# A change to a kernel

A Trainium2 kernel in raw Bass. Each change is traced through the code before it is run; then its result is given, and at the end why.

## The inputs

From the reference program:

~~~python
D_MODEL = 1024
BATCH = 1
SEQ = 1024
DEPTH = 1
GRID_W = 64
CTX_LEN = 256
M_HEADS = 8
M_HEAD_DIM = D_MODEL // M_HEADS
M_WIDTH = M_HEADS * M_HEAD_DIM
CHUNK = 128
SC_WIDTH = D_MODEL
FF_HIDDEN = ((8 * D_MODEL // 3 + 127) // 128) * 128
EPS = 1e-6
M_INIT = -1e30
N_GATES = 4 * M_HEADS
OFF_Q = 0
OFF_K = M_WIDTH
OFF_V = 2 * M_WIDTH
OFF_G = 3 * M_WIDTH
OFF_O = OFF_G + N_GATES
OFF_SB = OFF_O + M_WIDTH
OFF_SC = OFF_SB + SC_WIDTH
OFF_SX = OFF_SC + SC_WIDTH
OFF_MG = OFF_SX + SC_WIDTH
IN_COLS = OFF_MG + 2 * D_MODEL
CTX_COLS = OFF_O
kernel_name = "hybrid_mlstm_shortconv_convffn_prefix_block"
_drawn_inputs = setup_inputs
def setup_inputs(seed: int = 0) -> dict:
    key = jax.random.key(seed)
    ks = jax.random.split(key, 24)
    f32 = jnp.float32
    def nrm(k, shape, s):
        return jax.random.normal(k, shape, f32) * s
    L = DEPTH
    fb = jnp.linspace(3.0, 6.0, M_HEADS, dtype=f32)
    gk = jax.random.split(ks[11], 4)
    gate_b = jnp.concatenate([nrm(gk[0], (L, M_HEADS), 0.1),
                              fb + nrm(gk[1], (L, M_HEADS), 0.1),
                              nrm(gk[2], (L, M_HEADS), 0.1),
                              fb + nrm(gk[3], (L, M_HEADS), 0.1)], axis=-1)
    return {
        "x": nrm(ks[0], (BATCH, SEQ, D_MODEL), 1.0),
        "c": nrm(ks[1], (BATCH, D_MODEL), 1.0),
        "ctx": nrm(ks[2], (BATCH, CTX_LEN, D_MODEL), 1.0),
        "c_ctx": nrm(ks[3], (D_MODEL,), 1.0),
        "ada_w": nrm(ks[4], (L, D_MODEL, 6 * D_MODEL), 0.5 * D_MODEL ** -0.5),
        "ada_b": nrm(ks[5], (L, 6 * D_MODEL), 0.01),
        "norm1_g": 1.0 + nrm(ks[6], (L, D_MODEL), 0.02),
        "norm2_g": 1.0 + nrm(ks[7], (L, D_MODEL), 0.02),
        "w_in": nrm(ks[8], (L, D_MODEL, IN_COLS), D_MODEL ** -0.5),
        "qk_conv_w": nrm(ks[9], (L, 3, 2 * M_WIDTH), 3 ** -0.5),
        "qk_conv_b": nrm(ks[10], (L, 2 * M_WIDTH), 0.01),
        "gate_b": gate_b,
        "mnorm_g": 1.0 + nrm(ks[12], (L, M_WIDTH), 0.02),
        "w_m_out": nrm(ks[13], (L, M_WIDTH, D_MODEL), M_WIDTH ** -0.5),
        "sc_conv_w": nrm(ks[14], (L, 3, SC_WIDTH), 3 ** -0.5),
        "sc_conv_b": nrm(ks[15], (L, SC_WIDTH), 0.01),
        "w_c_out": nrm(ks[16], (L, SC_WIDTH, D_MODEL), SC_WIDTH ** -0.5),
        "w_o": nrm(ks[17], (L, D_MODEL, D_MODEL), D_MODEL ** -0.5),
        "w_up": nrm(ks[18], (L, D_MODEL, 2 * FF_HIDDEN), D_MODEL ** -0.5),
        "ff_conv_w": nrm(ks[19], (L, 3, 3, FF_HIDDEN), 1.0 / 3.0),
        "ff_conv_b": nrm(ks[20], (L, FF_HIDDEN), 0.01),
        "w_down": nrm(ks[21], (L, FF_HIDDEN, D_MODEL), FF_HIDDEN ** -0.5),
        "final_g": 1.0 + nrm(ks[22], (D_MODEL,), 0.02),
    }
def setup_inputs(seed=0):
    import zlib
    import numpy as np
    out = dict(_drawn_inputs(seed))
    spreads = {}
    factors = {'ctx': 52.84,
     'c_ctx': 32.984,
     'ada_b': 4.43,
     'norm1_g': 7.344,
     'norm2_g': 64.0,
     'qk_conv_b': 200.0,
     'mnorm_g': 200.0,
     'sc_conv_b': 200.0,
     'ff_conv_b': 200.0,
     'final_g': 23.738,
     'qk_conv_w': 8.0,
     'gate_b': 8.0,
     'w_m_out': 4.477}
    for name, (base, spread) in spreads.items():
        noise = np.random.default_rng([zlib.crc32(name.encode()), seed]).standard_normal(out[name].shape)
        drawn = base * np.exp(spread * noise) if base else spread * noise
        out[name] = __import__('jax').numpy.asarray(drawn.astype(out[name].dtype))
    for name, factor in factors.items():
        out[name] = (out[name] * factor).astype(out[name].dtype)
    return out
~~~

## The kernel

This version passes the check below. Parts that the changes do not touch are left out, as marked.

~~~python
from contextlib import ExitStack
import concourse.bass as bass
from concourse import mybir
F32 = mybir.dt.float32
F32R = mybir.dt.float32r
ALU = mybir.AluOpType
ACT = mybir.ActivationFunctionType
AX_X = mybir.AxisListType.X
P = 128
D = 1024
KT = D // P
T = 1024
TC = 256
TA = TC + T
HALF = 512
H = 8
CH = 128
NC = TA // CH
NCC = TC // CH
# ... lines 20 to 23 left out
AC = 256
NAL = 6 * D // AC
NAL1 = 2 * D // AC
NAS = 5
PASS = 4
JP = PASS * AC // P
FF = 2816
# ... lines 31 to 40 left out
ADA_B, N1G, N2G, MNG, SCB, SCW = 0, 48, 56, 64, 72, 80
QKW, QKB, FFB, FFW = 128, 176, 192, 256
PAR_ROWS = (SCW + 3 * KT, FFB + FF // P - 128, 128, 9 * (FF // P) - 128)
B_CTX, B_S, B_T, B_G, B_O = 2, 3, 5, 6, 7
B_KV = (B_T, B_G, B_O, B_T, B_G)
N_SETUP = 18
N_PAR = 11
# ... lines 48 to 52 left out
N_GATE = 0
# ... lines 54 to 60 left out
def at(count):
    return count + 1
class Tile:
    def __init__(self, base, per=0, i=0, down=0):
        self.slot = base % 2
        self.n = base + per * i if per else base
        self.nth = base // 2 + (per // 2) * i if per else base // 2
        self.base, self.per, self.i, self.down = base, per, i, down
        self.p = self.n - down
    def ahead(self, k):
        return Tile(self.base + k, self.per, self.i, self.down)
class Chain:
    def __init__(self, eng, sem):
        self.eng, self.sem, self.count, self.i, self.first = eng, sem, 0, None, 0
    def step(self, ins):
        ins.then_inc(self.sem, 1)
        self.count += 1
        self.eng.wait_ge(self.sem, self.value())
# ... lines 79 to 88 left out
def layer(nc, x, c, ctx, c_ctx, ada_w, ada_b, norm1_g, norm2_g, w_in, qk_conv_w, qk_conv_b, gate_b,
# ... lines 90 to 99 left out
    adw = rows(ada_w[0])
# ... lines 101 to 104 left out
    with ctx_:
# ... lines 106 to 115 left out
        op_hi = keep("op_hi", [P, KT, T], F32R)
        op_lo = keep("op_lo", [P, KT, T], F32R)
        w_raw = keep("w_raw", [P, 2, KT, P])
        w_hi = keep("w_hi", [P, 2, KT, P], F32R)
        w_lo = keep("w_lo", [P, 2, KT, P], F32R)
        ident = keep("ident", [P, P])
        ones = keep("ones", [P, P])
        par = keep("par", [P, 4 * P])
        mod = keep("mod", [P, 48, 2])
        gain = keep("gain", [P, 3, KT])
# ... lines 126 to 131 left out
        cs = keep("cs", [P, KT, 2])
        st2 = keep("st2", [P, 2, NL])
        st3 = keep("st3", [P, 24])
        ctx_hi, ctx_lo, cols, late, early, *above = scoped(
            ("ctx_hi", [P, KT, TC], F32R), ("ctx_lo", [P, KT, TC], F32R),
            ("cols", [P, 3, NC, 2, H], F32),
            ("late", [P, P], F32), ("early", [P, P], F32),
            ("raw", [P, T + TC + 8], F32),
            ("conv", [P, TA], F32), ("q_t", [P, T], F32), ("og", [P, T], F32), ("k_t", [P, TA], F32),
            ("v_t", [P, TA], F32),
            ("m_bc", [P, 2, T], F32), ("a_bc", [P, 2, TA], F32), ("k_tok", [P, NC, P], F32),
            ("v_tok", [P, NC, VW], F32), ("wgt", [P, NL, CH], F32), ("pt", [P, NL, CH], F32),
            ("qs", [P, 2, T], F32), ("vw", [P, NC, VW], F32), ("state", [P, 2, NC - 1, VW], F32),
            ("h_tok", [P, NL, P], F32), ("tiny", [P, 96], F32), ("h_tmp", [P, 3, P], F32))
        (raw, conv, q_t, og, k_t, v_t, m_bc, a_bc, k_tok, v_tok, wgt, pt, qs, vw, state, h_tok, tiny, h_tmp) = above
        LOW = 2 * KT * TC
        SHARED = LOW + 3 * NC * 2 * H + 2 * P
        HEADS = SHARED + (T + TC + 8) + 3 * TA + 2 * T
# ... lines 150 to 156 stand in the diff
                            ("acc", [P, PASS, AC], F32))
        (br_hi01, br_lo01, res, gth, mtmp, b_raw, br_hi27, br_lo27) = scoped(
            ("br_hi01", [P, 2, T], F32R), ("br_lo01", [P, 2, T], F32R),
            ("res", [P, KT, T], F32),
            ("gth", [P, 2, T], F32), ("mtmp", [P, T], F32), ("b_raw", [P, 2, T], F32),
            ("br_hi27", [P, KT - 2, T], F32R), ("br_lo27", [P, KT - 2, T], F32R))
        _, sq, sqsum, u_t, x_j = scoped(("below_sq", [P, LOW + KT * T], F32), ("sq", [P, T], F32),
                                        ("sqsum", [P, T], F32), ("u_t", [P, 2, HALF], F32),
                                        ("x_j", [P, 2, NL, P], F32))
        _, hid_hi, hid_lo, u_h = scoped(("below_hid", [P, LOW + KT * T], F32), ("hid_hi", [P, KT, T], F32R),
                                        ("hid_lo", [P, KT, T], F32R), ("u_h", [P, 2, HALF], F32))
        a_pad, cv, gv, diag = scoped(("a_pad", [P, ROWS + 2, GRID + 2], F32), ("cv", [P, T], F32),
                                     ("gv", [P, T], F32), ("diag", [P, NL // 2, P], F32))
        o_out, gbc, junk = scoped(("o_out", [P, 2, D], F32), ("gbc", [P, D], F32), ("junk", [P, D], F32))
        ps = ctx_.enter_context(nc.psum_tensor("ps", [P, 8, 512], F32))
        cond_in, par_in, gb_in, gb_out = sem("cond_in"), sem("par_in"), sem("gb_in"), sem("rows_out")
        x_loaded = [sem(f"x_loaded{b}") for b in range(3)]
        ada_in, late_in = [sem(f"ada_in{b}") for b in range(NAS)], [sem(f"late_in{b}") for b in range(2)]
        raw_in = [sem(f"raw_in{b}") for b in range(2)]
# ... lines 176 to 181 left out
        par_turned, par_ready = csem("par_turned"), csem("par_ready")
        cond_turned, cond_ready = csem("cond_turned"), csem("cond_ready")
        mod_done, mod_ready = csem("mod_done"), csem("mod_ready")
        sumsq, rms = csem("sumsq"), csem("rms")
        x_scaled, x_turned, x_mod = csem("x_scaled"), csem("x_turned"), csem("x_mod")
        act_hi, act_lo = csem("act_hi"), csem("act_lo")
        hi_ready, lo_ready = csem("hi_ready"), csem("lo_ready")
        full = [csem(f"full{b}") for b in range(2)]
        drained = [csem(f"drained{b}") for b in range(2)]
        ctx_full, ctx_drained = csem("ctx_full"), csem("ctx_drained")
# ... lines 192 to 202 left out
        mrow_ready, mod_turned, acc_ready = csem("mrow_ready"), csem("mod_turned"), csem("acc_ready")
# ... lines 204 to 214 left out
        op = [(op_hi[:, k, :], op_lo[:, k, :]) for k in range(KT)]
        ctx_op = [(ctx_hi[:, k, :], ctx_lo[:, k, :]) for k in range(KT)]
        br = [(br_hi01[:, k, :], br_lo01[:, k, :]) for k in range(2)] + \
             [(br_hi27[:, k, :], br_lo27[:, k, :]) for k in range(KT - 2)]
        hid = [(hid_hi[:, k, :], hid_lo[:, k, :]) for k in range(KT)]
        def products(dst, t, src, sl, ks, first, last, ready=None):
            for k in ks:
                if ready is not None:
                    nc.tensor.wait_ge(act_lo, at(ready + k + 1))
                hi, lo = src[k]
                for w, a in ((w_hi, hi), (w_hi, lo), (w_lo, hi)):
                    ins = nc.tensor.matmul(dst, w[:, t.slot, k, :], a[:, sl],
                                           start=(k == first and w is w_hi and a is hi),
# ... lines 228 to 233 stand in the diff
                pe.wait_ge(hi_ready, at(t.n + 1))
                pe.wait_ge(lo_ready, at(t.n + 1))
            def half_tile(t, half, between=None, src=op, ready=None):
                if half == 0:
                    weights(t)
                pe.wait_ge(drained[half], at(t.n))
                products(ps[:, half, :], t, src, HALVES[half], range(KT // 2), 0, KT - 1, ready)
                if between:
                    between()
                products(ps[:, half, :], t, src, HALVES[half], range(KT // 2, KT), 0, KT - 1,
                         ready).then_inc(full[half], 1)
            def ctx_tile(t, nth):
                weights(t)
                pe.wait_ge(ctx_drained, at(nth))
                products(ps[:, B_CTX, 0:TC], t, ctx_op, slice(0, TC), range(KT), 0, KT - 1).then_inc(ctx_full, 1)
            pe.wait_ge(setup, at(2))
# ... lines 250 to 296 stand in the diff
                    ctx_tile(t, k)
                for half in range(2):
                    half_tile(t, half)
            for q in range(3):
                pe.wait_ge(row_v if q == 0 else row_a, at(ROW_U if q == 0 else (ROW_WK if q == 1 else ROW_EM)))
                pe.wait_ge(row_cols, at(q))
                for ch in range(NC):
                    ins = nc.tensor.transpose(ps[:, B_S + ch // 8, (ch % 8) * 64:(ch % 8) * 64 + 64],
                                              (g_i, g_e, g_s)[q][:, ch * P:(ch + 1) * P], ident[0:64, 0:64])
                ins.then_inc(row_turned, 1)
            def turn_kv(g, j):
# ... lines 308 to 317 left out
                src = ((k_t, 2), (k_t, 6), (v_t, 2), (v_t, 6), (None, 0))[j]
                for q in range(4):
                    if j < 4:
                        a = src[0][:, (src[1] + q) * P:(src[1] + q + 1) * P]
# ... lines 322 to 396 left out
            def late_modulation(p):
# ... lines 398 to 401 left out
                ins.then_inc(mod_done, 1)
# ... lines 403 to 466 left out
            for size in GROUPS:
# ... lines 468 to 473 left out
                def down(t):
# ... lines 475 to 479 left out
                    for half in range(2):
                        products(ps[:, half, :], t, hid, HALVES[half], (size - 1,), 0,
                                 size - 1).then_inc(full[half], 1)
# ... lines 483 to 487 left out
            for l in range(NL):
# ... lines 489 to 493 left out
                for k in range(KT):
                    ins = nc.tensor.transpose(ps[:, 2 * (l % 4) + k // 4, (k % 4) * P:(k % 4 + 1) * P],
                                              res[:, k, l * P:(l + 1) * P], ident[:, :])
                ins.then_inc(f_turned, 1)
        @block.scalar
        def _(act):
            def hi_split(t):
                act.wait_ge(raw_in[t.slot], 16 * (t.nth + 1) + (48 if t.slot == 0 else 0))
                act.wait_ge(full[1], at(t.n - 1))
                nc.scalar.copy(w_hi[:, t.slot], w_raw[:, t.slot]).then_inc(hi_ready, 1)
            act.wait_ge(cond_turned, at(1))
            for v in range(2):
                nc.scalar.activation(cs[:, :, v], ps[:, 0, v * KT:(v + 1) * KT], ACT.Silu).then_inc(cond_ready, 1)
            for b in range(3):
# ... lines 508 to 534 stand in the diff
                act.wait_ge(act_lo, at(3 * KT))
                nc.scalar.copy(g_i[:, lo:lo + n], ps[0:64, src, 0:n])
                nc.scalar.copy(g_f[:, lo:lo + n], ps[64:128, src, 0:n]).then_inc(d, 1)
            hi_split(Tile(2))
            act.wait_ge(row_v, at(ROW_ABS))
            nc.scalar.activation(g_e[:, :], g_e[:, :], ACT.Exp).then_inc(row_a, 1)
            act.wait_ge(row_a, at(ROW_EXP))
            nc.scalar.activation(g_s[:, :], g_e[:, :], ACT.Ln, bias=1.0).then_inc(row_a, 1)
            def drain_half(i, k, half, dst, waits=()):
                n = N_HEAD + 4 * i + k
                act.wait_ge(full[half], at(n + 1))
                for s, c in waits:
                    act.wait_ge(s, at(c))
                nc.scalar.copy(dst, ps[:, half, :]).then_inc(drained[half], 1)
            def drain_ctx(i, k, dst, waits=()):
                act.wait_ge(ctx_full, at(2 * i + k + 1))
                for s, c in waits:
                    act.wait_ge(s, at(c))
                nc.scalar.copy(dst, ps[:, B_CTX, 0:TC]).then_inc(ctx_drained, 1)
            def o_half(i, half):
                act.wait_ge(full[half], at(N_HEAD + 4 * i + 4))
                act.wait_ge(k_ready, at(i + 1))
                nc.scalar.activation(conv[:, half * HALF:(half + 1) * HALF], ps[:, half, :], ACT.Tanh,
                                     scale=0.5).then_inc(drained[half], 1)
            def tanh_q(i):
# ... lines 560 to 562 left out
                nc.scalar.activation(q_t[:, :], conv[:, TC:TA], ACT.Tanh, scale=0.5).then_inc(tanh_ready, 1)
            def tanh_k(i):
# ... lines 565 to 567 left out
                nc.scalar.activation(k_t[:, :], conv[:, :], ACT.Tanh, scale=0.5).then_inc(tanh_ready, 1)
            def q_half(i, half):
                drain_half(i, 0, half, raw[:, 1 + half * HALF:1 + (half + 1) * HALF], ((conv_ready, 2 * i),))
            def k_half(i, half):
                drain_half(i, 1, half, raw[:, 1 + half * HALF:1 + (half + 1) * HALF], ((conv_ready, 2 * i + 1),))
            def k_ctx(i):
                drain_ctx(i, 1, raw[:, T + 3:T + 3 + TC], ((conv_ready, 2 * i),))
            def v_half(i, half):
                drain_half(i, 2, half, v_t[:, TC + half * HALF:TC + (half + 1) * HALF], ((turned, 5 * i),))
            def v_ctx(i):
                drain_ctx(i, 2, v_t[:, 0:TC], ((turned, 5 * i),))
            def kv_tokens(g, j):
# ... lines 580 to 585 left out
                src = ps[:, B_KV[j], :].rearrange("p (c n) -> p c n", n=P)
                if j < 2:
                    nc.scalar.copy(k_tok[:, NCC + 4 * j:NCC + 4 * j + 4, :], src).then_inc(tok_ready, 1)
                elif j < 4:
                    nc.scalar.copy(v_tok[:, NCC + 4 * j - 8:NCC + 4 * j - 4, 0:P], src).then_inc(tok_ready, 1)
                else:
                    nc.scalar.copy(k_tok[:, 0:NCC, :], src[:, 0:NCC, :])
                    nc.scalar.copy(v_tok[:, 0:NCC, 0:P], src[:, NCC:2 * NCC, :]).then_inc(tok_ready, 1)
            def exp_weights(g, d):
                act.wait_ge(expo_ready, at(2 * g + d + 1))
                nc.scalar.activation(wgt[:, :, :], wgt[:, :, :], ACT.Exp, scale=-1.0).then_inc(wexp_ready, 1)
# ... lines 597 to 614 left out
            for row, need, scale in ((g_f, ROW_AX, 1.0), (g_e, ROW_WX, 1.0), (g_s, ROW_EX, -1.0)):
                act.wait_ge(row_v, at(need))
                nc.scalar.activation(row[:, :], row[:, :], ACT.Exp, scale=scale).then_inc(row_a, 1)
# ... lines 618 to 627 left out
            def c_half(half, n):
                act.wait_ge(full[half], at(n + 1))
                act.wait_ge(drained[1], at(n - 1))
                nc.scalar.copy(q_t[:, half * HALF:(half + 1) * HALF], ps[:, half, :]).then_inc(drained[half], 1)
            def conv_tile(k, i=0):
                return Tile(N_CONV + k, 6, i)
            def z_part(hi_tile, n):
                act.wait_ge(drained[0], at(n + 1))
                act.wait_ge(drained[1], at(n + 1))
                nc.scalar.copy(hi_tile, k_t[:, 0:T]).then_inc(z_hi_ready, 1)
# ... lines 638 to 657 left out
            def gate_half(t, slot, half):
                act.wait_ge(full[half], at(t.n + 1))
                act.wait_ge(drained[half], at(t.n))
                nc.scalar.activation(gth[:, slot, HALVES[half]], ps[:, half, :], ACT.Tanh,
                                     scale=0.5).then_inc(drained[half], 1)
            def branch_hi(k):
                act.wait_ge(br_in[k % 2], 16 * (k // 2 + 1))
                nc.scalar.copy(br[k][0], b_raw[:, k % 2, :]).then_inc(br_hi_ready, 1)
            for stage, base in enumerate((N_MIX_C, N_MIX_M)):
                if stage:
                    act.wait_ge(full[1], at(N_MIX_M))
# ... lines 669 to 687 left out
            act.wait_ge(full[1], at(N_MIX_M + 2 * KT - 2))
            def merged(j):
                act.wait_ge(mix_ready, at(2 * j + 2))
                nc.scalar.mul(op_hi[:, j, :], res[:, j, :], 0.5).then_inc(act_hi, 1)
# ... lines 692 to 698 left out
            def residual(j):
                act.wait_ge(xj_turned, at(j + 1))
                act.wait_ge(act_lo, at(4 * KT))
                nc.scalar.copy(res[:, ds(j, 1), :].rearrange("p a (b n) -> p (a b) n", n=HALF),
                               ps[:, B_S:B_S + 2, :]).then_inc(xres_ready, 1)
# ... lines 704 to 707 left out
            def second_norm():
                act.wait_ge(pad_ready, at(1))
                for half, sl in enumerate(HALVES):
                    for k in range(KT):
                        t = KT * half + k
                        act.wait_ge(ut_ready, at(t + 1))
                        if t >= 2:
                            act.wait_ge(act_lo, at(4 * KT + t - 1))
                        nc.scalar.activation(u_h[:, k % 2, :], u_t[:, k % 2, :], ACT.Identity,
                                             scale=gain[:, 2, k:k + 1],
                                             bias=mod[:, 3 * KT + k, 0:1]).then_inc(uh_ready, 1)
                        act.wait_ge(uh_ready, at(t + 1))
                        nc.scalar.copy(op_hi[:, k, sl], u_h[:, k % 2, :]).then_inc(act_hi, 1)
                        if (half, k) == (1, 2):
                            a_half(Tile(N_FFN), 0, 0)
            def a_half(t, f, half):
                act.wait_ge(full[half], at(t.n + 1))
# ... lines 725 to 728 left out
            def hidden_tile(n, i, f, first_half=0):
# ... lines 730 to 733 left out
                for half in range(2):
                    act.wait_ge(full[half], at(tg.n + 1))
                    act.wait_ge(ul_ready, at(f))
                    nc.scalar.copy(gv[:, HALVES[half]], ps[:, half, :]).then_inc(drained[half], 1)
# ... lines 738 to 741 left out
                act.wait_ge(full[1], at(n))
                nc.scalar.copy(hid_hi[:, ds(i, 1), :], gv[:, :]).then_inc(uh_ready, 1)
            n, done = N_FFN, 0
            second_norm()
            for group, size in enumerate(GROUPS):
# ... lines 747 to 763 left out
        def _(dve):
            vec = nc.vector
            chain = Chain(dve, v_step)
            def lo_split(t):
                dve.wait_ge(hi_ready, at(t.n + 1))
                vec.tensor_tensor(w_lo[:, t.slot], w_raw[:, t.slot], w_hi[:, t.slot].bitcast(F32),
                                  ALU.subtract).then_inc(lo_ready, 1)
            def scale_tokens(b):
                dve.wait_ge(rms, at(b + 1))
# ... lines 773 to 811 stand in the diff
                dve.wait_ge(row_v, at(rows_done[0]))
            rows_done = [0]
            F, B = slice(0, 32), slice(32, 64)
            dve.wait_ge(ctx_drained, at(1))
            dve.wait_ge(drained[0], at(1))
            dve.wait_ge(drained[1], at(1))
            dve.wait_ge(gb_in, 64)
            row(vec.tensor_scalar(g_f[:, :], g_f[:, :], gbias[:, 1:2], None, ALU.add))
            row(vec.scalar_tensor_tensor(out=g_e[:, :], in0=g_f[:, :], scalar=-1.0, in1=g_f[:, :],
                                         op0=ALU.mult, op1=ALU.min))
            lo_split(Tile(2))
            dve.wait_ge(row_a, at(ROW_EXP))
            row(vec.tensor_scalar(g_b[:, :], g_e[:, :], 1.0, None, ALU.add))
            row(vec.scalar_tensor_tensor(out=g_b[:, :], in0=g_b[:, :], scalar=-1.0, in1=g_e[:, :],
                                         op0=ALU.add, op1=ALU.subtract))
# ... lines 827 to 829 left out
            row(vec.tensor_tensor(g_s[:, :], g_s[:, :], g_b[:, :], ALU.subtract))
            row(vec.scalar_tensor_tensor(out=g_f[:, :], in0=g_f[:, :], scalar=0.0, in1=g_s[:, :],
                                         op0=ALU.min, op1=ALU.subtract))
            def row_sums():
# ... lines 834 to 836 left out
                row(vec.scalar_tensor_tensor(out=g_i[:, :], in0=g_i[:, :], scalar=gbias[:, 0:1], in1=g_b[:, :],
                                             op0=ALU.add, op1=ALU.subtract))
# ... lines 839 to 866 left out
            def conv3(src, dst, n, w, b, last):
# ... lines 868 to 872 left out
                ins = vec.scalar_tensor_tensor(out=dst, in0=src[:, 2:2 + n], scalar=w(2), in1=dst,
                                               op0=ALU.mult, op1=ALU.add)
                ins.then_inc(conv_ready, 1) if last else chain.step(ins)
# ... lines 876 to 939 left out
            def carry(g, d, j):
                dve.wait_ge(g_full, at(6 * g + 3 * d + j + 1))
                dve.wait_ge(o_full, at(6 * g))
                for q in range(3):
# ... lines 944 to 947 left out
                    else:
                        ch = SCAN[d][k]
                        end = ch * CH + (CH - 1 if d == 0 else 0)
                        ins = vec.scalar_tensor_tensor(out=state[:, d, k, :], in0=state[:, d, k - 1, :],
# ... lines 952 to 1005 left out
            for q in range(3):
                dve.wait_ge(row_turned, at(q + 1))
                src = ps[:, B_S:B_S + 2, :].rearrange("p b n -> p (b n)")[:, 0:64 * NC].rearrange(
                    "p (c d h) -> p c d h", d=2, h=32)[:, :, :, 0:H]
                vec.tensor_copy(cols[:, q], src).then_inc(row_cols, 1)
# ... lines 1011 to 1027 left out
            def c_times_x(half, n):
                dve.wait_ge(full[half], at(n + 1))
# ... lines 1030 to 1032 left out
            def sc_conv(j, n):
# ... lines 1034 to 1036 left out
                dst = conv[:, TC:TA]
# ... lines 1038 to 1041 left out
            def times_b(j, half, n):
                dve.wait_ge(full[half], at(n + 1))
# ... lines 1044 to 1046 left out
            def z_low(tiles, j, k):
                hi, lo = (a[:, ds(k, 1), :].rearrange("p a n -> p (a n)") for a in tiles)
                dve.wait_ge(z_hi_ready, at(j + 1))
                vec.tensor_tensor(lo, k_t[:, 0:T], hi.bitcast(F32), ALU.subtract).then_inc(br_lo_ready, 1)
            def mac(p, q):
                dve.wait_ge(late_in[q % 2], 16 * (PASS // 2) * p + 16 * (q // 2 + 1))
                if q == 0:
                    dve.wait_ge(mod_done, at(NAL1 + p))
                for k in range(KT):
                    if k == 0:
                        ins = vec.tensor_scalar(acc[:, q, :], aw[:, q % 2, k, :], cs[:, k, 0:1], None, ALU.mult)
                    else:
                        ins = vec.scalar_tensor_tensor(out=acc[:, q, :], in0=aw[:, q % 2, k, :], scalar=cs[:, k, 0:1],
# ... lines 1060 to 1063 left out
            def late_modulation(p):
                dve.wait_ge(mod_done, at(NAL1 + 1 + p))
                vec.tensor_tensor(mod[:, ds(JP * p + 2 * KT, JP), 0], ps[:, B_G, 0:JP],
                                  par[:, ds(JP * p + (ADA_B + 2 * KT), JP)], ALU.add).then_inc(mod_read, 1)
# ... lines 1068 to 1093 left out
            def mixed(stage, j, t, slot):
                for half, sl in enumerate(HALVES):
                    dve.wait_ge(full[half], at(t.n + 1))
                    dve.wait_ge(drained[half], at(t.n))
                    dst = res[:, ds(j, 1), sl].rearrange("p a n -> p (a n)")
# ... lines 1099 to 1102 left out
                    if stage:
                        dve.wait_ge(drained[half], at(t.n + 1))
                        vec.tensor_tensor(dst, dst, mtmp[:, sl], ALU.add).then_inc(mix_ready, 1)
            def branch_lo(k):
                dve.wait_ge(br_hi_ready, at(k + 1))
                vec.tensor_tensor(br[k][1], b_raw[:, k % 2, :], br[k][0].bitcast(F32),
                                  ALU.subtract).then_inc(br_lo_ready, 1)
            def merged(j):
                dve.wait_ge(act_hi, at(3 * KT // 2 + j + 1))
                vec.scalar_tensor_tensor(out=op_lo[:, j, :], in0=res[:, j, :], scalar=0.5,
                                         in1=op_hi[:, j, :].bitcast(F32), op0=ALU.mult,
                                         op1=ALU.subtract).then_inc(act_lo, 1)
            for stage, base in enumerate((N_MIX_C, N_MIX_M)):
                for k in range(2):
# ... lines 1117 to 1119 left out
                    lo_split(Tile(base + k + 2))
                if not stage:
                    late_modulation(KT // 2 - 1)
                    dve.wait_ge(mod_read, at(KT // 2))
                    vec.scalar_tensor_tensor(out=gain[:, 2, :], in0=mod[:, 4 * KT:5 * KT, 0], scalar=1.0,
                                             in1=par[:, N2G:N2G + KT], op0=ALU.add, op1=ALU.mult).then_inc(mod_ready, 1)
                with dve.Fori(0, KT // 2 - 1) as i:
                    for k in range(2):
                        t = Tile(base + 2 * k + 2, 4, i)
                        mixed(stage, 2 * i + k, t, k)
                        lo_split(t.ahead(2))
                        lo_split(t.ahead(3))
                if stage:
                    for j in range(4):
                        merged(j)
                mixed(stage, KT - 2, Tile(base + 2 * KT - 2), 0)
                lo_split(Tile(base + 2 * KT))
                if stage:
                    for j in range(4, KT - 1):
                        merged(j)
# ... lines 1140 to 1146 stand in the diff
                dve.wait_ge(stat_done, at(half + 1))
                vec.tensor_scalar(st2[:, 0, part], ps[:, B_O, part], 1.0 / D, EPS, ALU.mult,
                                  ALU.add).then_inc(n2_sum, 1)
            def factors(half):
                part = slice(4 * half, 4 * half + 4)
                dve.wait_ge(n2_rms, at(half + 1))
                if half:
                    dve.wait_ge(factor_spread, at(1))
                vec.tensor_tensor(diag[:, :, :], ident[:, :].unsqueeze(1).broadcast_to([P, 4, P]),
                                  st2[:, 1, part].unsqueeze(2).broadcast_to([P, 4, P]),
                                  ALU.mult).then_inc(n2_ready, 1)
            def added(i, last=False):
                for k in range(2):
                    t = Tile(N_WO + k, 2, i)
                    dve.wait_ge(xres_ready, at(2 * i + k + 1))
                    for half, sl in enumerate(HALVES):
                        dve.wait_ge(full[half], at(t.n + 1))
                        dst = res[:, ds(2 * i + k, 1), sl].rearrange("p a n -> p (a n)")
                        vec.scalar_tensor_tensor(out=dst, in0=ps[:, half, :], scalar=mod[:, ds(2 * i + (2 * KT + k), 1), 0],
                                                 in1=dst, op0=ALU.mult, op1=ALU.add).then_inc(drained[half], 1)
                        dve.wait_ge(drained[half], at(t.n + 1))
                        chain.step(vec.tensor_tensor(sq[:, sl], dst, dst, ALU.mult))
                        vec.tensor_tensor(sqsum[:, sl], sqsum[:, sl], sq[:, sl], ALU.add).then_inc(sqsum_ready, 1)
# ... lines 1170 to 1185 left out
            def low(half, k):
                dve.wait_ge(act_hi, at(3 * KT // 2 + KT + KT * half + k + 1))
                vec.tensor_tensor(op_lo[:, k, HALVES[half]], u_h[:, k % 2, :], op_hi[:, k, HALVES[half]].bitcast(F32),
                                  ALU.subtract).then_inc(act_lo, 1)
# ... lines 1190 to 1205 left out
            for group, size in enumerate(GROUPS):
                with dve.Fori(0, size) as i:
# ... lines 1208 to 1216 left out
                    for tap in (0, 1, 2, 3, 5, 6, 7, 8):
                        r, w = tap // 3, tap % 3
                        ins = vec.scalar_tensor_tensor(out=out3, in0=a_pad[:, r:r + ROWS, w:w + GRID],
# ... lines 1220 to 1230 left out
                    vec.tensor_tensor(hid_lo[:, ds(i, 1), :].rearrange("p a n -> p (a n)"), gv[:, :],
                                      hid_hi[:, ds(i, 1), :].rearrange("p a n -> p (a n)").bitcast(F32),
                                      ALU.subtract).then_inc(ul_ready, 1)
# ... lines 1234 to 1236 left out
                def down(j, t, more):
                    for half in range(2):
                        dve.wait_ge(full[half], at(t.n + 1))
                        dst = res[:, ds(j, 1), half * HALF:(half + 1) * HALF].rearrange("p a n -> p (a n)")
                        vec.scalar_tensor_tensor(out=dst, in0=ps[:, half, :], scalar=mod[:, ds(j + 5 * KT, 1), 0],
                                                 in1=dst, op0=ALU.mult, op1=ALU.add).then_inc(drained[half], 1)
# ... lines 1243 to 1262 left out
        def _(pool):
# ... lines 1264 to 1274 left out
            for b in range(3):
                src = ctx_tok if b == 2 else x_tok[:, 4 * b:4 * b + 4, :]
                gp.dma_start(x_in[:, 4 * b:4 * b + (NCC if b == 2 else 4), :], src).then_inc(x_loaded[b], 16)
# ... lines 1278 to 1286 left out
            def inverse_root(src, tmp, dst, scale, n, count):
                gp.tensor_scalar(tmp, src, scale, EPS, ALU.mult, ALU.add).then_inc(p_step, 1)
                pool.wait_ge(p_step, at(count))
                return gp.tensor_tensor(dst, tmp, power[:, 0:n], ALU.pow)
            for b in range(3):
                n = 4 if b < 2 else NCC
                pool.wait_ge(sumsq, at(4 * b + n))
                inverse_root(*(stat[:, q, 4 * b:4 * b + n] for q in range(3)), 1.0 / D, n, b + 1).then_inc(rms, 1)
            pool.wait_ge(act_lo, at(3 * KT))
# ... lines 1296 to 1309 left out
            def broadcast_rows(g):
                for d in range(2):
                    gp.dma_start(m_bc[:, d, :], m_rows[d, ds(g, 1), TC:TA].broadcast_to([P, T])).then_inc(bc_in, 16)
                    gp.dma_start(a_bc[:, d, :], a_rows[d, ds(g, 1), :].broadcast_to([P, TA])).then_inc(bc_in, 16)
# ... lines 1314 to 1346 left out
            pool.wait_ge(mod_done, at(NAL1 + KT // 2))
# ... lines 1348 to 1358 left out
            for half in range(2):
                part = slice(4 * half, 4 * half + 4)
# ... lines 1361 to 1363 left out
            gp.dma_start(gbc[:, :], final_g.rearrange("(a d) -> a d", a=1).broadcast_to([P, D])).then_inc(gbc_in, 16)
            for l in range(NL):
                pool.wait_ge(f_sum, at(l + 1))
                inverse_root(*(st3[:, 8 * q + l:8 * q + l + 1] for q in range(3)), 1.0 / D, 1, 4 + l).then_inc(f_rms, 1)
        @block.sync
        def _(sp):
            def par_rows(row, src, n):
                sp.dma_start(prow[row % P:row % P + n, row // P, :], src).then_inc(par_in, 16)
            def tiles(v, pattern="(t p) -> t p"):
                return v.rearrange(pattern, p=P)
# ... lines 1374 to 1382 stand in the diff
            par_rows(MNG, tiles(mnorm_g[0]), KT)
            par_rows(SCB, tiles(sc_conv_b[0]), KT)
            par_rows(SCW, tiles(sc_conv_w[0], "a (t p) -> (a t) p"), 3 * KT)
            par_rows(QKW, tiles(qk_conv_w[0], "a (t p) -> (a t) p"), 6 * KT)
            par_rows(QKB, tiles(qk_conv_b[0]), 2 * KT)
            par_rows(FFB, tiles(ff_conv_b[0]), FT)
# ... lines 1389 to 1394 stand in the diff
                for k in range(2):
                    sp.dma_start(gbias[32 * d:32 * d + H, k:k + 1], gb[2 * d + k]).then_inc(gb_in, 16)
            sp.wait_ge(setup, at(11))
            for k in range(2):
                for d in range(2):
                    c0 = 64 * k + 32 * d
                    w0 = OFF_G + H * (2 * d + k)
                    sp.dma_start(w_raw[:, 0, :, c0:c0 + H], win[:, :, w0:w0 + H]).then_inc(raw_in[0], 16)
            for n in range(NAS, NAL1):
                sp.wait_ge(mod_done, at(n - NAS + 1))
                ada_load(n)
            def load(t, src, col, kt=KT):
                columns = src[:, :, ds(col, P)]
                sp.wait_ge(lo_ready, at(t.n - 1))
                sp.dma_start(w_raw[:, t.slot, 0:kt], columns).then_inc(raw_in[t.slot], 16)
            with sp.Fori(0, H) as i:
                for k, off in enumerate((OFF_Q, OFF_K, OFF_V, OFF_O)):
                    load(Tile(N_HEAD + k, 4, i), win, i * P + off)
            with sp.Fori(0, KT // 2) as i:
                for k in range(6):
                    load(Tile(N_CONV + k, 6, i), win, i * (2 * P) + (k // 3 * P + (OFF_SC, OFF_SX, OFF_SB)[k % 3]))
            for base, off, w in ((N_MIX_C, OFF_MG + D, wco), (N_MIX_M, OFF_MG, wmo)):
                for k in range(2):
                    load(Tile(base + k), win, off + k * P)
                with sp.Fori(0, KT // 2 - 1) as i:
                    for k in range(2):
                        load(Tile(base + 2 * k + 2, 4, i), w, i * (2 * P) + k * P)
# ... lines 1422 to 1438 left out
            for l in range(NL):
                sp.wait_ge(f_ready, at(l + 1))
                sp.dma_start(out_tok[l], o_out[:, l % 2, :]).then_inc(y_out[l % 2], 16)
            for s_ in y_out:
                sp.wait_ge(s_, 16 * (NL // 2))
# ... lines 1444 to 1460 left out
~~~

## The check

Each version is built for the chip and then run in the instruction-level simulator with its race detector on. The run must end, and the outputs must be finite and agree with the reference within bounds. A version can fail by a data race, a semaphore race, a deadlock, NaN or inf, wrong values, a read of memory that it has not written, or a refusal by the build. The simulator fills memory that was never written with NaN and refuses most reads of bytes that still belong to an earlier tile. The race detector takes semaphore waits and drains, with what follows from them, as order. Queue order serves between TensorE's matmuls and transposes, except in the row-tile case below; on another engine it does not order a compute instruction's write after an earlier compute instruction's read, whatever the distance. It also counts as data races, when nothing orders them, two engines on one PSUM bank and 32-partition quadrant, reads included; two matmuls from different row tiles of one tiling mode into one bank and quadrant; and two Pool instructions in which different Q7 cores both read or both write the same 16 partitions, the cores being counted from each operand's start partition. A wait on an engine's compute instruction covers its earlier compute instructions. Most reads of SBUF or PSUM bytes last written under another tensor's name are refused, padding included.

## Change 1, to the kernel above

~~~diff
--- before.py
+++ after.py
@@ -150,7 +150,7 @@
         _, x_in, ht, aw0, prow, crow, mrow, stat, gbias, mp = scoped(
             ("below_x", [P, SHARED], F32), ("x_in", [P, NC, D], F32), ("ht", [P, 2, HALF], F32),
             ("aw0", [P, NAS, KT, AC], F32), ("prow", [P, 4, P], F32), ("crow", [2 * KT, P], F32),
-            ("mrow", [2, 2 * D], F32), ("stat", [P, 3, 16], F32), ("gbias", [64, 2], F32), ("mp", [64, 2, NC], F32))
+            ("mrow", [2, 2, 2 * AC], F32), ("stat", [P, 3, 16], F32), ("gbias", [64, 2], F32), ("mp", [64, 2, NC], F32))
         _, g_i, g_f, g_e, g_b, g_m, g_d, g_r, g_s = scoped(
             ("below_g", [P, HEADS], F32), *[(f"g_{n}", [64, TA], F32) for n in "ifebmdrs"])
         _, aw, acc = scoped(("below_aw", [P, HEADS], F32), ("aw", [P, 2, KT, AC], F32),
@@ -228,6 +228,13 @@
                                            stop=(k == last and w is w_lo))
             return ins
         HALVES = (slice(0, HALF), slice(HALF, T))
+        class Item:
+            def __init__(self, t):
+                self.k, self.b = divmod(t, 3)
+                self.v = self.b // 2
+                self.width, self.tokens = ((HALF, 4), (HALF, 4), (TC, NCC))[self.b]
+                self.src, self.sl = (op, HALVES[self.b]) if self.b < 2 else (ctx_op, slice(0, TC))
+                self.hi, self.lo = (a[:, self.sl] for a in self.src[self.k])
         @block.tensor
         def _(pe):
             def weights(t):
@@ -250,47 +257,54 @@
             pe.wait_ge(cond_in, 32)
             nc.tensor.transpose(ps[:, 0, 0:2 * KT], crow[:, :], ident[0:2 * KT, 0:2 * KT]).then_inc(cond_turned, 1)
             pe.wait_ge(cond_ready, at(2))
-            for load in range(NAL1):
-                pe.wait_ge(ada_in[load % NAS], 16 * (load // NAS + 1))
-                for k in range(KT):
-                    ins = nc.tensor.matmul(ps[0:2, B_CTX + load // 2, (load % 2) * AC:(load % 2 + 1) * AC], cs[:, k, :],
-                                           aw0[:, load % NAS, k, :], start=(k == 0), stop=(k == KT - 1))
-                ins.then_inc(mod_done, 1)
-                if load == 3:
-                    pe.wait_ge(par_in, 16 * N_PAR)
-                    for q, n in enumerate(PAR_ROWS):
-                        nc.tensor.transpose(ps[:, 1, q * P:q * P + n], prow[0:n, q, :],
-                                            ident[0:n, 0:n]).then_inc(par_turned, 1)
-            for jt in range(2 * KT):
-                pe.wait_ge(mrow_ready, at(jt // 4 + 1))
-                ins = nc.tensor.transpose(ps[:, 0, 2 * jt:2 * jt + 2], mrow[:, jt * P:(jt + 1) * P], ident[0:2, 0:2])
-            ins.then_inc(mod_turned, 1)
+            def modulation(g):
+                for q in range(2):
+                    load = 2 * g + q
+                    pe.wait_ge(ada_in[load % NAS], 16 * (load // NAS + 1))
+                    if g >= 2:
+                        pe.wait_ge(mrow_ready, at(g - 1))
+                    for k in range(KT):
+                        ins = nc.tensor.matmul(ps[0:2, B_G + g % 2, q * AC:(q + 1) * AC], cs[:, k, :],
+                                               aw0[:, load % NAS, k, :], start=(k == 0), stop=(k == KT - 1))
+                    ins.then_inc(mod_done, 1)
+            def turn_modulation(g):
+                pe.wait_ge(mrow_ready, at(g + 1))
+                pe.wait_ge(mod_ready, at(3 * g))
+                for q in range(4):
+                    jt = q // 2 * KT + 2 * g + q % 2
+                    ins = nc.tensor.transpose(ps[:, B_T, 2 * jt:2 * jt + 2], mrow[:, g % 2, q * P:(q + 1) * P],
+                                              ident[0:2, 0:2])
+                ins.then_inc(mod_turned, 1)
+            modulation(0)
+            pe.wait_ge(par_in, 16 * N_PAR)
+            for q, n in enumerate(PAR_ROWS):
+                nc.tensor.transpose(ps[:, 1, q * P:q * P + n], prow[0:n, q, :], ident[0:n, 0:n]).then_inc(par_turned, 1)
+            turn_modulation(0)
             def turn_input(t):
-                b, k = t // KT, t % KT
-                n = 4 if b < 2 else NCC
-                if k == 0:
-                    pe.wait_ge(x_scaled, at(4 * b + n))
-                if t >= 3:
-                    pe.wait_ge(x_mod, at(t - 2))
+                x = Item(t)
+                if t < 2:
+                    pe.wait_ge(x_scaled, at(NC))
                 else:
-                    pe.wait_ge(mrow_ready, at(4))
-                for j in range(n):
-                    ins = nc.tensor.transpose(ps[:, B_S + t % 3, j * P:(j + 1) * P],
-                                              x_in[:, 4 * b + j, k * P:(k + 1) * P], ident[:, :])
+                    pe.wait_ge(x_mod, at(t - 1))
+                for j in range(x.tokens):
+                    ins = nc.tensor.transpose(ps[:, B_S + t % 2, j * P:(j + 1) * P],
+                                              x_in[:, 4 * x.b + j, x.k * P:(x.k + 1) * P], ident[:, :])
                 ins.then_inc(x_turned, 1)
-            for t in range(3):
-                turn_input(t)
+            turn_input(0)
+            turn_input(1)
             weights(Tile(N_GATE))
             for t in range(3 * KT):
-                half, k = t // KT, t % KT
-                dst, src, sl = ((ps[:, half, :], op, HALVES[half]) if half < 2 else
-                                (ps[:, B_CTX, 0:TC], ctx_op, slice(0, TC)))
+                x = Item(t)
                 pe.wait_ge(act_lo, at(t + 1))
-                ins = products(dst, Tile(N_GATE), src, sl, (k,), 0, KT - 1)
-                if k == KT - 1:
-                    ins.then_inc((full[0], full[1], ctx_full)[half], 1)
-                if t + 3 < 3 * KT:
-                    turn_input(t + 3)
+                dst = ps[:, x.b, :] if x.b < 2 else ps[:, B_CTX, 0:TC]
+                ins = products(dst, Tile(N_GATE), x.src, x.sl, (x.k,), 0, KT - 1)
+                if x.k == KT - 1:
+                    ins.then_inc((full[0], full[1], ctx_full)[x.b], 1)
+                if t + 2 < 3 * KT:
+                    turn_input(t + 2)
+                if t % 6 == 3 and t < 3 * KT - 6:
+                    modulation(t // 6 + 1)
+                    turn_modulation(t // 6 + 1)
             for k in range(4):
                 t = Tile(N_HEAD + k)
                 if k in (1, 2):
@@ -508,27 +522,24 @@
                 act.wait_ge(x_loaded[b], 16)
                 for j in range(4 if b < 2 else NCC):
                     act.wait_ge(sumsq, at(4 * b + j))
-                    nc.scalar.activation(ps[:, B_G:B_G + 2, :].rearrange("p b n -> p (b n)"), x_in[:, 4 * b + j, :],
+                    nc.scalar.activation(ps[:, B_S:B_S + 2, :].rearrange("p b n -> p (b n)"), x_in[:, 4 * b + j, :],
                                          ACT.Square, accum_out=stat[:, 0, 4 * b + j:4 * b + j + 1]).then_inc(sumsq, 1)
-            def modulate(b):
-                v, n = (0, HALF) if b < 2 else (1, TC)
-                hi = op_hi[:, :, b * HALF:(b + 1) * HALF] if b < 2 else ctx_hi[:, :, :]
-                for k in range(KT):
-                    t = b * KT + k
-                    act.wait_ge(x_turned, at(t + 1))
-                    if t >= 2:
-                        act.wait_ge(act_lo, at(t - 1))
-                    nc.scalar.activation(ht[:, t % 2, 0:n], ps[:, B_S + t % 3, 0:n], ACT.Identity,
-                                         scale=gain[:, v, k:k + 1], bias=mod[:, k, v:v + 1]).then_inc(x_mod, 1)
-                    if k % 2 == 0:
-                        act.wait_ge(x_mod, at(t + 1))
-                        nc.scalar.copy(hi[:, k, :], ht[:, t % 2, 0:n]).then_inc(act_hi, 1)
-            for n in range(2):
-                act.wait_ge(raw_in[n], 64 if n == 0 else 16)
-                nc.scalar.copy(w_hi[:, n], w_raw[:, n]).then_inc(hi_ready, 1)
-            act.wait_ge(mod_ready, at(3))
-            for b in range(3):
-                modulate(b)
+            act.wait_ge(raw_in[0], 64)
+            nc.scalar.copy(w_hi[:, 0], w_raw[:, 0]).then_inc(hi_ready, 1)
+            for t in range(3 * KT):
+                x = Item(t)
+                if t % 6 == 0:
+                    act.wait_ge(mod_ready, at(t // 2 + 3))
+                act.wait_ge(x_turned, at(t + 1))
+                if t >= 2:
+                    act.wait_ge(act_lo, at(t - 1))
+                nc.scalar.activation(ht[:, t % 2, 0:x.width], ps[:, B_S + t % 2, 0:x.width], ACT.Identity,
+                                     scale=gain[:, x.v, x.k:x.k + 1], bias=mod[:, x.k, x.v:x.v + 1]).then_inc(x_mod, 1)
+                if t % 2 == 0:
+                    act.wait_ge(x_mod, at(t + 1))
+                    nc.scalar.copy(x.hi, ht[:, t % 2, 0:x.width]).then_inc(act_hi, 1)
+            act.wait_ge(raw_in[1], 16)
+            nc.scalar.copy(w_hi[:, 1], w_raw[:, 1]).then_inc(hi_ready, 1)
             for src, lo, n, f, d in ((0, TC, HALF, full[0], drained[0]), (1, TC + HALF, HALF, full[1], drained[1]),
                                      (B_CTX, 0, TC, ctx_full, ctx_drained)):
                 act.wait_ge(f, at(1))
@@ -773,39 +784,48 @@
                 for j in range(4 if b < 2 else NCC):
                     vec.tensor_scalar(x_in[:, 4 * b + j, :], x_in[:, 4 * b + j, :],
                                       stat[:, 2, 4 * b + j:4 * b + j + 1], None, ALU.mult).then_inc(x_scaled, 1)
-            def low_parts(b):
-                n = HALF if b < 2 else TC
-                for k in range(KT):
-                    t = b * KT + k
-                    hi, lo = (a[:, HALVES[b]] for a in op[k]) if b < 2 else ctx_op[k]
-                    if k % 2:
-                        dve.wait_ge(x_mod, at(t + 1))
-                        chain.step(vec.tensor_copy(hi, ht[:, t % 2, 0:n]))
-                    else:
-                        dve.wait_ge(act_hi, at(t // 2 + 1))
-                    vec.tensor_tensor(lo, ht[:, t % 2, 0:n], hi.bitcast(F32), ALU.subtract).then_inc(act_lo, 1)
-            for b in range(3):
-                scale_tokens(b)
+            def low_part(t):
+                x = Item(t)
+                if t % 2:
+                    dve.wait_ge(x_mod, at(t + 1))
+                    chain.step(vec.tensor_copy(x.hi, ht[:, t % 2, 0:x.width]))
+                else:
+                    dve.wait_ge(act_hi, at(t // 2 + 1))
+                vec.tensor_tensor(x.lo, ht[:, t % 2, 0:x.width], x.hi.bitcast(F32), ALU.subtract).then_inc(act_lo, 1)
+            def modulation_row(g):
+                dve.wait_ge(mod_done, at(2 * g + 2))
+                if g >= 2:
+                    dve.wait_ge(mod_turned, at(g - 1))
+                vec.tensor_copy(mrow[:, g % 2, :], ps[0:2, B_G + g % 2, :]).then_inc(mrow_ready, 1)
+            def modulation(g):
+                tiles = slice(2 * g, 2 * g + 2)
+                def pair(a):
+                    return a.rearrange("p (s j) v -> p s j v", s=2)[:, :, tiles, :]
+                dve.wait_ge(mod_turned, at(g + 1))
+                vec.tensor_tensor(pair(mod[:, 0:2 * KT, :]), pair(ps[:, B_T, 0:4 * KT].rearrange("p (j v) -> p j v", v=2)),
+                                  pair(par[:, ADA_B:ADA_B + 2 * KT].unsqueeze(2).broadcast_to([P, 2 * KT, 2])),
+                                  ALU.add).then_inc(mod_ready, 1)
+                dve.wait_ge(mod_ready, at(3 * g + 1))
+                for v in range(2):
+                    vec.scalar_tensor_tensor(out=gain[:, v, tiles], in0=mod[:, KT + 2 * g:KT + 2 * g + 2, v], scalar=1.0,
+                                             in1=par[:, N1G + 2 * g:N1G + 2 * g + 2], op0=ALU.add,
+                                             op1=ALU.mult).then_inc(mod_ready, 1)
+            modulation_row(0)
             dve.wait_ge(par_turned, at(4))
             for q, n in enumerate(PAR_ROWS):
                 vec.tensor_copy(par[:, q * P:q * P + n], ps[:, 1, q * P:q * P + n]).then_inc(par_ready, 1)
             dve.wait_ge(par_ready, at(4))
+            modulation(0)
+            for b in range(3):
+                scale_tokens(b)
             chain.step(vec.tensor_scalar(gate5[:, :], par[:, MNG:MNG + KT], 0.5, None, ALU.mult))
-            for b in range(4):
-                dve.wait_ge(mod_done, at(2 * b + 2))
-                vec.tensor_copy(mrow[:, b * HALF:(b + 1) * HALF], ps[0:2, B_CTX + b, :]).then_inc(mrow_ready, 1)
             lo_split(Tile(0))
+            for t in range(3 * KT):
+                low_part(t)
+                if t % 6 == 3 and t < 3 * KT - 6:
+                    modulation_row(t // 6 + 1)
+                    modulation(t // 6 + 1)
             lo_split(Tile(1))
-            dve.wait_ge(mod_turned, at(1))
-            vec.tensor_tensor(mod[:, 0:2 * KT, :], ps[:, 0, 0:4 * KT].rearrange("p (j v) -> p j v", v=2),
-                              par[:, ADA_B:ADA_B + 2 * KT].unsqueeze(2).broadcast_to([P, 2 * KT, 2]),
-                              ALU.add).then_inc(mod_ready, 1)
-            dve.wait_ge(mod_ready, at(1))
-            for v in range(2):
-                vec.scalar_tensor_tensor(out=gain[:, v, :], in0=mod[:, KT:2 * KT, v], scalar=1.0,
-                                         in1=par[:, N1G:N1G + KT], op0=ALU.add, op1=ALU.mult).then_inc(mod_ready, 1)
-            for b in range(3):
-                low_parts(b)
             def row(ins):
                 ins.then_inc(row_v, 1)
                 rows_done[0] += 1
@@ -1140,7 +1160,7 @@
                 mixed(stage, KT - 1, Tile(base + 2 * KT - 1), 1)
                 lo_split(Tile(base + 2 * KT + 1))
             merged(KT - 1)
-            dve.wait_ge(mod_ready, at(4))
+            dve.wait_ge(mod_ready, at(13))
             chain.step(vec.memset(sqsum[:, :], 0.0))
             def mean_squares(half):
                 part = slice(4 * half, 4 * half + 4)
@@ -1374,9 +1394,10 @@
             sp.dma_start(crow[0:KT, :], tiles(c[0])).then_inc(cond_in, 16)
             sp.dma_start(crow[KT:2 * KT, :], tiles(c_ctx)).then_inc(cond_in, 16)
             def ada_load(n):
-                sp.dma_start(aw0[:, n % NAS], adw[:, :, n * AC:(n + 1) * AC]).then_inc(ada_in[n % NAS], 16)
-            for n in range(NAS):
-                ada_load(n)
+                c0 = n % 2 * D + n // 2 * AC
+                sp.dma_start(aw0[:, n % NAS], adw[:, :, c0:c0 + AC]).then_inc(ada_in[n % NAS], 16)
+            ada_load(0)
+            ada_load(1)
             par_rows(ADA_B, tiles(ada_b[0]), 48)
             par_rows(N1G, tiles(norm1_g[0]), KT)
             par_rows(N2G, tiles(norm2_g[0]), KT)
@@ -1389,6 +1410,8 @@
             ffw = tiles(ff_conv_w[0], "a b (t p) -> (a b t) p")
             par_rows(FFW, ffw[0:P], P)
             par_rows(FFW + P, ffw[P:9 * FT], 9 * FT - P)
+            for n in range(2, NAS):
+                ada_load(n)
             sp.wait_ge(setup, at(10))
             gb = gate_b[0].rearrange("(g h a) -> g h a", g=4, a=1)
             for d in range(2):
~~~

### Trace

1. Hunks in order.
- Allocation: `mrow` goes from [2, 2048] to [2, 2, 512], so `stat`, `gbias` and `mp` move down 1024 floats.
- New class `Item`: item t has k = t//3, b = t%3.
- PE: modulation in four groups g through banks 6/7, transposes of `mrow` into bank 5, input transposes in banks 3/4, and gate products interleaved over banks 0, 1 and 2.
- ACT: squares go to banks 3/4, the modulate loop follows `Item`, and the hi split of tile 1 moves after the loop.
- DVE: `low_part`, `modulation_row(g)`, `modulation(g)`, a new order, and `mod_ready` final wait 4 → 13.
- SP: `ada_load` columns and issue positions.

2. Layout. SHARED = 4096+480+256 = 4832, and HEADS = 4832+1288+3840+2048 = 12008. From 4832: `x_in` ends at 15072, `ht` 16096, `aw0` 26336, `prow` 26848, `crow` 26976, `mrow` 28000 (before 29024), `stat` 28048, `gbias` 28050, `mp` near 28070. Does `gbias` now fall under the gate rows, which live beside it? `g_i` to `g_s` end at 12008+8·1280 = 22248, so it does not. The head tensors reach further. VW is not printed; with 129, `tiny` lies near 27918..28014 and `h_tmp` near 28014..28398, across the new `stat`, `gbias` and `mp`. Those are tensors of a head's output stage, downstream of `m_bc`/`a_bc`, which are broadcast from finished rows and themselves lie over the g rows. `gbias` is read in the row sums. The first writes of `h_tmp` are left out, so only that dependence speaks for it.

3. Columns. Load n takes c0 = n%2·1024 + n//2·256. For g=1: load 2 gives columns 256..511 (shift tiles 2, 3), load 3 gives 1280..1535 (scale tiles 2, 3). In `mrow[:, 1, :]` q=0,1 are shift and q=2,3 scale; jt = q//2·8 + 2 + q%2 = 2, 3, 10, 11. This matches `mod[:, k]` as bias and `mod[:, KT + k]` in the gain. For g=3, jt = 6, 7, 14, 15, columns up to 32 of bank 5.

4. `modulation` on PE: two groups in one bank, q=0 then q=1, both with `start=(k == 0)`. The second start clears the bank's written-bits, but the first group has finished by then and its data stay. Bank 6+g%2 is reused at g=2, 3 after `mrow_ready, at(g - 1)`: g=2 waits for row copy 1, the copy of g=0. `mrow` slot g%2 is rewritten after `mod_turned, at(g - 1)`, the transposes of g-2. Bank 5: PE waits `mod_ready, at(3 * g)`, past the DVE read of g-1. All three reuses are closed.

5. `aw0` slots. Loads 0..4 fill slots 0..4. Load 5 (slot 0) waits `mod_done` 1, load 6 waits 2, load 7 (slot 2) waits 3, which is load 2's matmul. PE waits `ada_in[0]` at 32 for load 5. Each semaphore has one DMA in flight, since load n-5 was awaited by PE first.

6. Start without a cycle? PE `modulation(0)` → DVE `modulation_row(0)` → PE parameter transposes and `turn_modulation(0)` → DVE parameter copies and `modulation(0)`, reaching `mod_ready` 3. DVE scales tokens next, needing `rms` from Pool, which needs `sumsq` from ACT; the squares wait on none of these. PE `turn_input(0)` waits `x_scaled, at(NC)` = all 10, and DVE gives 10. ACT's hi split of tile 0 needs only `raw_in[0]` 64, which SP issues before its waits for loads 5..7. No cycle.

7. Squares in banks 3/4 against input transposes in 3/4: `sumsq` 10 → `rms` 3 → `x_scaled` 10 → PE. That orders them. In the meantime PE uses banks 6, 1 and 5, apart from 3/4.

8. Loop trips. t=0: ACT waits `mod_ready` 3 and `x_turned` 1, writes `ht[0]`, copies hi; DVE waits `act_hi` 1 and gives `act_lo` 1; PE multiplies into bank 0, then `turn_input(2)` into bank 3 after `x_mod` 1. t=3: PE waits `act_lo` 4, multiplies (k=1, bank 0), turns item 5 after `x_mod` 4, then runs `modulation(1)`. DVE after `low_part(3)` waits `mod_done` 4 and `mod_turned` 2; PE waits `mrow_ready` 2 and `mod_ready` 3. ACT meanwhile needs for t=5 `act_lo` 4, present, and for t=6 `mod_ready` 6, which DVE gives in group 1. The PE and DVE conditions agree: t = 3, 9, 15 give g = 1, 2, 3. At t=18 ACT waits 12. At t=21, 22, 23 k is 7 and `full[0]`, `full[1]`, `ctx_full` are raised. Turns end at item 23.

9. Could SP stall the load of tile 1? It stands behind load 7's wait on `mod_done` 3. PE reaches that at t=3, which needs only tile 0. ACT now splits tile 1 after item 23, DVE calls `lo_split(Tile(1))` after its loop, and PE needs it only at the head tile. A stall there would have been the trap of the old ACT position; the move removes it.

10. `ht` slot t%2 is rewritten after `act_lo, at(t - 1)`, item t-2 complete, and even items' ACT copy precedes that through `act_hi`. `act_hi` count t//2+1 ends at 12, `act_lo` at 24, the constants later waits use.

11. Do DVE writes of `mod` meet ACT's reads? For g=1 the written tiles are 2, 3, 10, 11, while ACT can be reading tiles 0, 1; for g=2 tiles 4, 5, 12, 13 against 2, 3. Disjoint, even as spans. `gain[:, v, tiles]` likewise. Reads are behind 3g+3.

12. Accumulation: banks 0, 1, 2 hold three open groups, one per bank, each started at k=0 only. Bank 0's earlier reader is ACT, closed by `cond_ready` 2. Bank 1's reader is the DVE parameter copy, closed by `par_ready, at(4)` and the later `act_lo`. Later uses of banks 3..7 follow PE's `act_lo` 24, which covers DVE's reads and through it ACT's.

13. Operands. `pair` gives [P, 2, 2, 2]: three free dims, within the 3-D patterns the Trainium skill's scalar-operand page names for tensor_tensor. One PSUM input, fp32 output to SBUF. `Item` yields slices of existing tensors. Local `x` hides the argument in PE and ACT; the printed lines there do not use the argument.

14. `mod_ready`: 4·3 = 12, plus one for `gain[:, 2]` = 13, matching the new wait. Region reuse: the gate rows over `x_in` and `aw0` are written behind `act_lo` 24, past `mod_done` 8 and `mod_turned` 4.

15. Weighing: every printed handshake closes. The riskiest new access is bank 5's piecemeal transposes beside the DVE reads, closed by `pe.wait_ge(mod_ready, at(3 * g))`. The remaining doubt is the moved `gbias`/`mp` under late head tensors, whose lines are left out. The forecast is that the version passes.

Verdict before the run: it passes the check (chance of passing: 85 in 100).

### Result

The version passed the check.

## Why change 1 passed

A near version deadlocked:

~~~text
DeadlockException: Deadlock detected!
simulate(): machine quiescent with 59 timeline(s) still parked — deadlock:
  core 0 I-4052: parked on SemWait { wait: SyncWait { sync_type: semaphore, id: 115, ant_name: Some("raw_in1"), wait_mode: sem_ge_imm, wait_value: Some(16), wait_reg: None }, receive_overhead_ns: 8 }
~~~

From that version to this one:

~~~diff
--- before.py
+++ after.py
@@ -525,7 +525,6 @@
                     nc.scalar.activation(ps[:, B_S:B_S + 2, :].rearrange("p b n -> p (b n)"), x_in[:, 4 * b + j, :],
                                          ACT.Square, accum_out=stat[:, 0, 4 * b + j:4 * b + j + 1]).then_inc(sumsq, 1)
-            for n in range(2):
-                act.wait_ge(raw_in[n], 64 if n == 0 else 16)
-                nc.scalar.copy(w_hi[:, n], w_raw[:, n]).then_inc(hi_ready, 1)
+            act.wait_ge(raw_in[0], 64)
+            nc.scalar.copy(w_hi[:, 0], w_raw[:, 0]).then_inc(hi_ready, 1)
             for t in range(3 * KT):
                 x = Item(t)
@@ -540,4 +539,6 @@
                     act.wait_ge(x_mod, at(t + 1))
                     nc.scalar.copy(x.hi, ht[:, t % 2, 0:x.width]).then_inc(act_hi, 1)
+            act.wait_ge(raw_in[1], 16)
+            nc.scalar.copy(w_hi[:, 1], w_raw[:, 1]).then_inc(hi_ready, 1)
             for src, lo, n, f, d in ((0, TC, HALF, full[0], drained[0]), (1, TC + HALF, HALF, full[1], drained[1]),
                                      (B_CTX, 0, TC, ctx_full, ctx_drained)):
@@ -822,9 +823,8 @@
             for t in range(3 * KT):
                 low_part(t)
-                if t == 3:
-                    lo_split(Tile(1))
                 if t % 6 == 3 and t < 3 * KT - 6:
                     modulation_row(t // 6 + 1)
                     modulation(t // 6 + 1)
+            lo_split(Tile(1))
             def row(ins):
                 ins.then_inc(row_v, 1)
~~~

The place most easily broken is where ACT asks for the slot 1 weights. SP issues that first `w_raw` slot 1 load only after its loop over loads 5 to 7, and load 7 waits for `mod_done` count 3. `modulation(0)` gives only 2; the third comes from PE's `modulation(1)`, after item 3's products, which need `act_lo` 4 and so ACT's first four modulated items.

Here ACT runs all 24 items first and only then executes `act.wait_ge(raw_in[1], 16)`. DVE likewise calls `lo_split(Tile(1))` after its loop, so nothing inside the loop needs slot 1.

The near version put the `raw_in[1]` wait before the item loop. That closes a ring: ACT waits for the load, SP for `mod_done`, PE for `act_lo`, DVE for ACT's items. The message names a wait on `raw_in1` for 16, which is exactly that moved wait. Its DVE line `if t == 3: lo_split(Tile(1))` had to move as well: with only ACT's copy moved, DVE would wait for `hi_ready` before `modulation_row(1)` while ACT waits for `mod_ready` 6 (not run).

The original kernel could wait early because PE ran all eight loads before any input item. The deciding rule comes from the code: each engine's stream blocks at its waits in order.

On a chip. No chip run of this version is shown, and a pass in the simulator leaves that open.

The trace in hindsight. The forecast was right. Step 9 decided it: it found SP's load behind load 7's wait on `mod_done` 3, placed that count at t=3, and named ACT's old position as the trap, which the near run confirms. Steps 6 and 8 supply the rest of the cycle check. Step 2 rested on a guessed VW of 129 and on left-out writes of `h_tmp`; the passing run settles that doubt for the simulator only.

To carry over. When a prologue is split so that a producer's later increments come from inside a loop, follow every DMA queued behind waits on those increments and check that no engine needs such a DMA before the loop trip that releases it.
